# A change to a kernel

A Trainium2 kernel in Tile. Each change is traced through the code before it is run; then its result is given, and at the end why.

## The inputs

From the reference program:

~~~python
D_MODEL = 1024
BATCH = 1
SEQ = 256
DEPTH = 1
ATT_HEAD_DIM = 128
ATT_HEADS = 8
ATT_WIDTH = ATT_HEADS * ATT_HEAD_DIM
MOBA_BLOCK = 256
MOBA_TOPK = 3
MOBA_QCHUNK = 64
REL_BUCKETS = 32
REL_MAX_DIST = 2048
MLSTM_HEADS = 4
MLSTM_WIDTH = D_MODEL
MLSTM_HEAD_DIM = MLSTM_WIDTH // MLSTM_HEADS
MLSTM_CHUNK = 64
QKV_BLOCK = 4
CONV_WIDTH = 4
MIX_WIDTH = ATT_WIDTH + MLSTM_WIDTH
IN_COLS = 4 * ATT_WIDTH + 2 * MLSTM_WIDTH
RMS_EPS = 1e-6
LN_EPS = 1e-5
kernel_name = "hymba_moba_mlstm_sandwich"
_first_inputs = setup_inputs
_narrow_inputs = setup_inputs
~~~

The reference program's inputs, by name, type and shape:

~~~text
x: float32 [1, 256, 1024]
rel_bias: float32 [32, 8]
g_pre: float32 [1, 1024]
g_post: float32 [1, 1024]
w_in: float32 [1, 1024, 6144]
conv_w: float32 [1, 4, 1024]
conv_b: float32 [1, 1024]
wq_m: float32 [1, 256, 4, 4]
wk_m: float32 [1, 256, 4, 4]
wv_m: float32 [1, 256, 4, 4]
w_if: float32 [1, 3072, 8]
b_if: float32 [1, 8]
mh_norm: float32 [1, 1024]
skip: float32 [1, 1024]
w_out: float32 [1, 2048, 1024]
~~~

## The kernel

This version passes the check below.

~~~python
import math
from contextlib import ExitStack
import numpy as np
import concourse.bass as bass
import concourse.tile as tile
from concourse import mybir
from concourse._compat import with_exitstack
F32 = mybir.dt.float32
F32R = mybir.dt.float32r
AF = mybir.ActivationFunctionType
OP = mybir.AluOpType
PSUM = bass.MemoryType.PSUM
DRAM = bass.MemoryType.DRAM
P = 128
D = 1024
S = 256
KT = D // P
AH = 8
MH = 4
EH = 256
NEG = -1.0e30
REL_BUCKETS = 32
REL_MAX_DIST = 2048
RMS_EPS = 1e-6
LN_EPS = 1e-5
WAKE = 11
VWAIT = 1
CONV = (1, 3, 4, 5)
GATES = 9
PBUF = 2
HEADS = 18
HSTEP = 2
ASTEP = 3
YOUNG = (28, 31)
TALL = 32 + MH
FIRST = ((23, 16, 22), (21, 17, 20), (12, 14, 18), (13, 15, 19),
         (8, 6, 10), (9, 7, 11), (2, 0, 4), (3, 1, 5))
def dram(ap, offset, dims):
    return bass.AP(tensor=ap.tensor, offset=ap.offset + offset, ap=[list(d) for d in dims])
@with_exitstack
def hybrid_layer(ctx, tc, x, xw, small, wide, bias_t, g_post, w_in, w_out, out):
    nc = tc.nc
    pe, act, dve, pool = nc.tensor, nc.scalar, nc.vector, nc.gpsimd
    cst = ctx.enter_context(tc.tile_pool(name="cst", bufs=1))
    def pad(n):
        cst.tile([P, n // 4], F32, name="pad%d" % n)
    wts = ctx.enter_context(tc.tile_pool(name="wts", bufs=3))
    wrk = ctx.enter_context(tc.tile_pool(name="wrk", bufs=2))
    psm = ctx.enter_context(tc.tile_pool(name="psm", bufs=8, space=PSUM))
    drm = ctx.enter_context(tc.tile_pool(name="drm", bufs=1, space=DRAM))
    ctx.enter_context(tc.manual_schedule())
    def bank(name):
        return psm.tile([P, 512], F32, tag="bank", name=name)
    def raw_tile(name):
        return wts.tile([P, 2048], F32, tag="raw", name=name)
    def half_kb(name, n):
        return wrk.tile([P, n], F32, tag="kb2", name=name, bufs=6)
    chunks = CHUNKS
    NIN = len(chunks)
    NALL = NIN + 8
    raws, his, los = {}, {}, {}
    def part_of(n, tag):
        o = 32 if n < NIN and chunks[n][:2] in (("v", 1), ("v", 2)) else 0
        return wts.tile([P, 2048 + 64], F32R, tag=tag, name="%s%d" % (tag, n))[:, o:o + 2048]
    def load_part(n, a, b):
        if n not in raws:
            raws[n] = raw_tile("raw%d" % n)
        src = dram(w_in, n * P * 2048 + a, [[2048, P], [1, b - a]]) if n < NIN else \
            dram(w_out, (n - NIN) * P * 2048 + a, [[2048, P], [1, b - a]])
        nc.sync.dma_start(raws[n][:, a:b], src)
    def load(n):
        if n < NALL:
            load_part(n, 0, 2048)
    def split_hi(n, i, parts=2):
        if n >= NALL:
            return
        if i == 0:
            his[n] = part_of(n, "hi")
        w = 2048 // parts
        sl = slice(i * w, (i + 1) * w)
        act.copy(his[n][:, sl], raws[n][:, sl])
    def split_lo(n, i, parts=2):
        if n >= NALL or n < 0:
            return
        if i == 0:
            los[n] = part_of(n, "lo")
        w = 2048 // parts
        sl = slice(i * w, (i + 1) * w)
        dve.tensor_tensor(los[n][:, sl], raws[n][:, sl], his[n][:, sl].bitcast(F32), OP.subtract)
    order = ORDER
    big = ctx.enter_context(tc.tile_pool(name="big", bufs=1))
    def big_pad(n, gaps=[]):
        gaps.append(n)
        big.tile([P, n // 4], F32, name="gap%d" % len(gaps))
    first = big.tile([P, 6144 + 8], F32, name="first")
    def third(i):
        return first[:, 2048 * i:2048 * (i + 1)].rearrange("p (k s) -> p k s", s=S)
    def block(part, k, n=1):
        o = 256 * FIRST[k][part]
        return first[:, o:o + 256 * n]
    def load_first(a, b):
        nc.sync.dma_start(first[:, a:b], dram(xw, a, [[6152, P], [1, b - a]]))
    sm = cst.tile([P, NSMALL], F32, name="sm")
    cols, wb, blk, sel, bif = (sm[:, o:o + n] for o, n in SMALL)
    wb = wb.rearrange("p (i t o) -> p i t o", i=3, o=4)
    for a, b in ((5632, 6152), (5120, 5632), (4096, 5120), (3072, 4096), (1536, 3072), (0, 1536)):
        load_first(a, b)
    load(2)
    nc.sync.dma_start(sm, small)
    ones = cst.tile([P, 256], F32, name="ones")
    pad(384)
    pad(32)
    dve.memset(ones, 1.0)
    hhi = cst.tile([P, KT, S], F32R, name="hhi")
    hlo = cst.tile([P, KT, S], F32R, name="hlo")
    ident = cst.tile([P, P], F32, name="ident")
    pool.affine_select(ident, ones[:, 0:P], pattern=[[1, P]], compare_op=OP.is_equal, fill=0.0,
                       base=0, channel_multiplier=-1)
    nhalf = cst.tile([P, 2], F32, name="nhalf")
    pool.memset(nhalf, -0.5)
    wake = wrk.tile([P, 2], F32, name="wake")
    act.activation(wake, ones[:, 0:2], AF.Silu)
    def stay_awake(n):
        wk = bank("wake")
        one = nc.const_aps.tensor(1.0, [P, P])
        for _ in range(n):
            pe.matmul(wk[:, 0:P], one, one, start=True, stop=True)
    stay_awake(WAKE)
    gcol = first[:, 6144:]
    xc = third(1)
    big_pad(96)
    sq = big.tile([P, 4, 2, S], F32, tag="ym0", name="sq")
    big_pad(192)
    part = big.tile([P, S], F32, tag="ym1v", name="part")
    def rms_squares(q):
        xq = first[:, 5120:6144].rearrange("p (i t s) -> p i t s", i=2, t=2)[:, :, 0, :] \
            if q == 0 else block(2, 2 * q, 2).rearrange("p (k s) -> p k s", s=S)
        act.activation(sq[:, q], xq, AF.Square)
    def rms_add(q):
        dve.tensor_tensor(sq[:, 0], sq[:, 0], sq[:, q], OP.add)
    def scale_and_split(q):
        if q == 0:
            for n in range(2):
                his[n] = part_of(n, "hi")
                los[n] = part_of(n, "lo")
        def scale(k):
            act.activation(hhi[:, k, :], block(2, k), AF.Copy, scale=gcol[:, k:k + 1])
            dve.scalar_tensor_tensor(hlo[:, k, :], block(2, k), gcol[:, k:k + 1],
                                     hhi[:, k, :].bitcast(F32), op0=OP.mult, op1=OP.subtract)
        def split(n, k, blocks):
            sl, w = slice(256 * k, 256 * (k + blocks)), block(n, k, blocks)
            act.copy(his[n][:, sl], w)
            dve.tensor_tensor(los[n][:, sl], w, his[n][:, sl].bitcast(F32), OP.subtract)
        k = 2 * q
        if q == 0:
            for i in range(2):
                scale(i)
                split(0, i, 1)
        else:
            scale(k)
            scale(k + 1)
            split(0, k, 2)
        split(1, k, 2)
    rcol = cst.tile([P, 2], F32, name="rcol")
    rbc = cst.tile([P, S], F32, name="rbc")
    def rms_sums():
        ss = bank("ss")
        for t in range(2):
            pe.matmul(ss[:, 2 * t:2 * t + 2], part[:, t * P:(t + 1) * P], ones[:, 0:2],
                      start=True, stop=True)
        return ss
    def rms_root(ss):
        dve.tensor_scalar(rcol, ss[:, 0:4].rearrange("p (t i) -> p t i", i=2)[:, :, 0], 1.0 / D,
                          RMS_EPS, op0=OP.mult, op1=OP.add)
        pool.tensor_tensor(rcol, rcol, nhalf, OP.pow)
    def rms_diag():
        dg = half_kb("dg", S)
        for t in range(2):
            dve.tensor_scalar(dg[:, t * P:(t + 1) * P], ident, rcol[:, t:t + 1], None, op0=OP.mult)
        return dg
    def rms_spread(dg):
        rp = bank("rp")
        pe.matmul(rp[:, 0:S], ones[:, 0:P], dg, start=True, stop=True)
        dve.tensor_copy(rbc, rp[:, 0:S])
    wgt = cst.tile([P, 16, 32], F32, name="wgt")
    bd = big.tile([P, 16, P], F32R, tag="ym0", name="bd").bitcast(F32)
    bda, bdv = bd[:, 0:8, :], bd[:, 8:16, :]
    bias = None
    big_pad(224)
    xma = big.tile([P, 6, S + 3], F32, tag="xm", name="xma")
    big_pad(192)
    xms = xma, big.tile([P, 2, S + 3], F32, tag="xmv", name="xmb")
    def xm(f, n=1):
        t, f = (xms[0], f) if f < 6 else (xms[1], f - 6)
        return t[:, f, :] if n == 1 else t[:, f:f + n, :]
    big_pad(32)
    v1h = big.tile([P, 2, MH, EH + 2], F32R, tag="v1", name="v1h")
    v1l = big.tile([P, 2, MH, EH + 2], F32R, name="v1l")
    big_pad(32)
    tmp = big.tile([P, 1288], F32, tag="ym1", name="tmp")
    tmpv = big.tile([P, 576], F32, tag="ym1v", name="tmpv")
    big_pad(64)
    wkr = tmp[:, 0:128]
    wifr = tmp[:, 128:896].rearrange("p (i n) -> p i n", i=3)
    nc.sync.dma_start(tmp[:, 0:896], wide)
    load(3)
    load(4)
    def setup_early():
        for t in xms:
            pool.memset(t[:, :, 0:3], 0.0)
        for v, one in ((v1h, 1.0), (v1l, 0.0)):
            v = v.bitcast(F32)
            pool.memset(v[:, :, :, EH:EH + 1], one)
            pool.memset(v[:, :, :, EH + 1:], 0.0)
        pool.memset(wgt, 0.0)
    def setup():
        qk = half_kb("qk", 128).rearrange("p (t j o) -> p t j o", j=4, o=4)
        dve.tensor_tensor(qk, wb[:, 0].unsqueeze(2).to_broadcast([P, 8, 4, 4]),
                          wkr.rearrange("p (t j o) -> p t j o", j=4, o=4), OP.mult)
        aqk = cst.tile([P, 8, 4], F32, name="aqk")
        dve.tensor_reduce(aqk, qk, axis=mybir.AxisListType.X, op=OP.add)
        dve.tensor_scalar(aqk, aqk, EH ** -0.5, None, op0=OP.mult)
        for t in range(8):
            for dst, src in ((bda, aqk), (bdv, wb[:, 2])):
                pool.tensor_tensor(dst[:, t, :].rearrange("p (m j) -> p m j", j=4),
                                   src[:, t, :].unsqueeze(1).to_broadcast([P, 32, 4]),
                                   blk.unsqueeze(2).to_broadcast([P, 32, 4]), OP.mult)
        yield 1
        weff = tmpv[:, 384:576].rearrange("p (i t g) -> p i t g", i=3, g=8)
        for i in range(3):
            wf = half_kb("wf", 256).rearrange("p (t g o) -> p t g o", g=8, o=4)
            dve.tensor_tensor(wf, wb[:, i].unsqueeze(2).to_broadcast([P, 8, 8, 4]),
                              wifr[:, i].rearrange("p (t o g) -> p t g o", g=8, o=4), OP.mult)
            dve.tensor_reduce(weff[:, i], wf, axis=mybir.AxisListType.X, op=OP.add)
            yield 1
        dve.tensor_tensor(wgt[:, 0:8, 0:8], weff[:, 0], weff[:, 1], OP.add)
        dve.tensor_copy(wgt[:, 8:16, 0:8], weff[:, 2])
    side = []
    def spawn(gen, at):
        side.append([at, gen])
    def run_side(slot):
        for item in side[::-1 if slot in YOUNG or slot >= 2 * NIN else 1]:
            if item[0] <= slot:
                wait = next(item[1], None)
                if wait is None:
                    side.remove(item)
                else:
                    item[0] = slot + wait
    ymh = yml = None
    dl = cst.tile([P, MH, 384], F32, name="dl")
    gc = cst.tile([P, 4, MH], F32, name="gc")
    qp = u = None
    def conv(c, ps):
        dve.tensor_tensor(xm(2 * c, 2)[:, :, 3:], ps, rb2, OP.mult)
        yield CONV[c]
        cv = half_kb("cv", 512).rearrange("p (i n) -> p i n", n=S)
        for i in range(2):
            f = 2 * c + i
            act.activation(cv[:, i], xm(f)[:, 0:S], AF.Copy, scale=cols[:, 8 + f:9 + f])
        yield 1
        for i in range(2):
            f = 2 * c + i
            for j in range(1, 4):
                dve.scalar_tensor_tensor(cv[:, i], xm(f)[:, j:j + S],
                                         cols[:, 8 + 8 * j + f:9 + 8 * j + f], cv[:, i],
                                         op0=OP.mult, op1=OP.add)
            yield 1
            act.activation(xc[:, f, :], cv[:, i], AF.Silu, bias=cols[:, 40 + f:41 + f])
        yield VWAIT
        vps = bank("vps").rearrange("p (t n) -> p t n", n=EH)
        places = [(t, i) for t in range(2) for i in range(2)]
        for t, i in places[::-1] if c == 1 else places:
            f = 2 * c + i
            pe.matmul(vps[:, t, i * P:(i + 1) * P], xm(f)[:, 3 + t * P:3 + (t + 1) * P],
                      bdv[:, f, :], start=True, stop=True)
        act.copy(v1h[:, :, c, 0:EH], vps)
        yield 1
        dve.tensor_tensor(v1l[:, :, c, 0:EH], vps, v1h[:, :, c, 0:EH].bitcast(F32), OP.subtract)
        qps = bank("qps").rearrange("p (a n) -> p a n", n=S)
        for i in range(2):
            pe.matmul(qps[:, i, :], bda[:, 2 * c + i, :], xc[:, 2 * c + i, :], start=True, stop=True)
        act.copy(qp[:, 2 * c:2 * c + 2, :], qps)
    pad(512)
    def row(name):
        return cst.tile([MH, S], F32, name=name)
    def gates():
        gp = bank("gp")
        for n in range(16):
            g = n % 4
            rhs = xc[:, n, :] if n < 8 else xm(n - 8)[:, 3:]
            pe.matmul(gp[32 * g:32 * g + 32, 0:S], wgt[:, n, :], rhs, start=n < 4, stop=n >= 12,
                      tile_position=(0, 32 * g))
        gsb = half_kb("gsb", S)
        act.copy(gsb, gp[:, 0:S])
        yield 1
        gif = bank("gif")
        pe.matmul(gif[0:TALL, 0:S], sel, gsb, start=True, stop=True)
        fb, lf, fc, ar = [row(n) for n in ("fb", "lf", "fc", "ar")]
        mx, gd = lf, fb
        dve.tensor_scalar(fb, gif[32:TALL, 0:S], bif[32:TALL, 1:2], None, op0=OP.add)
        dve.scalar_tensor_tensor(lf, fb, -1.0, fb, op0=OP.mult, op1=OP.min)
        yield 1
        act.activation(lf, lf, AF.Exp)
        act.activation(lf, lf, AF.Ln, bias=1.0)
        yield 1
        dve.scalar_tensor_tensor(lf, fb, 0.0, lf, op0=OP.min, op1=OP.subtract)
        dve.tensor_tensor_scan(fc, ones[0:MH, :], lf, 0.0, OP.mult, OP.add)
        dve.scalar_tensor_tensor(ar, gif[0:MH, 0:S], bif[0:MH, 0:1], fc, op0=OP.add, op1=OP.subtract)
        dve.tensor_tensor_scan(mx, ones[0:MH, :], ar, 0.0, OP.mult, OP.max)
        dve.tensor_tensor(fb, fc, mx, OP.add)
        dve.tensor_scalar(mx, mx, -1.0, None, op0=OP.mult)
        yield 1
        act.activation(gd, fb, AF.Exp, scale=-1.0)
        mdr = drm.tile([MH, S], F32, name="mdr")
        nc.gpsimd.dma_start(mdr, mx)
        nc.gpsimd.dma_start(dl[:, :, 0:S], dram(mdr, 0, [[0, P], [S, MH], [1, S]]))
        nc.gpsimd.dma_start(dl[:, :, S:], dram(mdr, P, [[0, P], [S, MH], [1, P]]))
        for o in (0, S):
            pool.affine_select(dl[:, :, o:o + P], dl[:, :, o:o + P], pattern=[[0, MH], [1, P]],
                               compare_op=OP.is_ge, fill=NEG, base=0, channel_multiplier=-1)
        yield 1
        cp = bank("cp")
        for i, (src, t) in enumerate(((ar, 0), (ar, 1), (gd, 0), (gd, 1))):
            pe.transpose(cp[:, 4 * i:4 * i + 4], src[:, t * P:(t + 1) * P], ident[0:MH, 0:MH])
        dve.tensor_copy(gc, cp[:, 0:16].rearrange("p (a h) -> p a h", h=MH))
    def mlstm_head(h):
        act.activation(dl[:, h, 0:S], dl[:, h, 0:S], AF.Exp, bias=gc[:, 0, h:h + 1])
        act.activation(dl[:, h, S:], dl[:, h, S:], AF.Exp, bias=gc[:, 1, h:h + 1])
        yield 1
        sp = bank("sp")
        for i in range(2):
            f = 2 * h + i
            pe.matmul(sp[:, 0:S], xc[:, f, 0:P], qp[:, f, :], start=i == 0, stop=i == 1)
        for i in range(2):
            f = 2 * h + i
            pe.matmul(sp[:, S:384], xc[:, f, P:], qp[:, f, P:], start=i == 0, stop=i == 1)
        g = half_kb("gmat", 384)
        dve.tensor_tensor(g, sp[:, 0:384], dl[:, h, :], OP.mult)
        yield 1
        gh = wrk.tile([P, 2, 384], F32R, name="gsplit", bufs=PBUF)
        act.copy(gh[:, 0], g)
        yield 1
        dve.tensor_tensor(gh[:, 1], g, gh[:, 0].bitcast(F32), OP.subtract)
        yield 1
        st = wrk.tile([P, 2, 6], F32, name="st")
        mv = wrk.tile([P, 2, 2], F32, name="mv")
        den = wrk.tile([P, 2], F32, name="den")
        nps = []
        for t in range(2):
            n = bank("nps")
            for i, (a, b) in enumerate(((0, v1h), (1, v1h), (0, v1l))):
                for s in range(t + 1):
                    o = S if s else t * P
                    pe.matmul(n[:, 0:EH + 2], gh[:, a, o:o + P], b[:, s, h, :],
                              start=i == 0 and s == 0, stop=i == 2 and s == t)
            nps.append(n)
        for t in range(2):
            dve.bn_stats(st[:, t, :], nps[t][:, 0:EH])
            dve.tensor_copy(den[:, t:t + 1], nps[t][:, EH:EH + 1])
            dve.bn_aggr(mv[:, t, :], st[:, t, :])
        al = wrk.tile([P, 2], F32, name="al")
        dve.scalar_tensor_tensor(al, den, -1.0, gc[:, 2:4, h], op0=OP.mult, op1=OP.max)
        dve.tensor_tensor(al, al, den, OP.max)
        dve.scalar_tensor_tensor(al, al, LN_EPS, al, op0=OP.mult, op1=OP.mult)
        dve.tensor_tensor(al, al, mv[:, :, 1], OP.add)
        pool.tensor_tensor(al, al, nhalf, OP.pow)
        be = wrk.tile([P, 2], F32, name="be")
        dve.scalar_tensor_tensor(be, mv[:, :, 0], -1.0, al, op0=OP.mult, op1=OP.mult)
        yield 1
        hn = wrk.tile([P, 2, EH], F32, name="hn", bufs=1)
        for t in range(2):
            act.activation(hn[:, t, :], nps[t][:, 0:EH], AF.Identity, bias=be[:, t:t + 1],
                           scale=al[:, t:t + 1])
        for e in range(2):
            f = 2 * h + e
            pool.tensor_scalar(u[:, f, :], xc[:, f, :], cols[:, 56 + f:57 + f], None, op0=OP.mult)
        yield 1
        ht = bank("ht").rearrange("p (e n) -> p e n", n=S)
        for e in range(2):
            for t in range(2):
                pe.transpose(ht[:, e, t * P:(t + 1) * P], hn[:, t, e * P:(e + 1) * P], ident)
        for e in range(2):
            f = 2 * h + e
            dve.scalar_tensor_tensor(u[:, f, :], ht[:, e, :], cols[:, 48 + f:49 + f], u[:, f, :],
                                     op0=OP.mult, op1=OP.add)
    gs, yah = {}, {}
    yal = cst.tile([P, 8, S], F32R, name="yal")
    pad(64)
    ym = {}
    gq = {}
    rb2 = rbc.unsqueeze(1).to_broadcast([P, 2, S])
    def attend(h):
        g, v0 = gq[h // 2]
        qt, kt, v1 = g[0], g[1], g[2]
        i = h % 2
        sp = bank("as")
        pe.matmul(sp[:, 0:S], qt[:, i, P:], kt[:, i, :], start=True, stop=True)
        pe.matmul(sp[:, S:384], qt[:, i, 0:P], kt[:, i, 0:P], start=True, stop=True)
        e = half_kb("ae", 384)
        mn = wrk.tile([P, 2], F32, name="amn")
        rs = wrk.tile([P, 2], F32, name="ars")
        parts = ((0, 0, S), (1, S, 384))
        for a, o, z in parts:
            dve.tensor_tensor_reduce(e[:, o:z], sp[:, o:z], bias[:, h, S - (z - o):], -1.0, 3.0e38,
                                     OP.add, OP.min, mn[:, a:a + 1])
        yield 1
        for a, o, z in parts:
            act.activation(e[:, o:z], e[:, o:z], AF.Exp, scale=-1.0, bias=mn[:, a:a + 1],
                           accum_out=rs[:, a:a + 1])
        yield 1
        dve.reciprocal(rs, rs)
        for a, o, z in parts:
            dve.tensor_scalar(e[:, o:z], e[:, o:z], rs[:, a:a + 1], None, op0=OP.mult)
        yield 1
        tp = bank("atp")
        for n, o in enumerate((S, 0, P)):
            pe.transpose(tp[:, n * P:(n + 1) * P], e[:, o:o + P], ident)
        pt = wrk.tile([P, 2, S], F32R, tag="gsplit", name="apt", bufs=PBUF)
        p1 = half_kb("ap1", P)
        act.copy(pt[:, 0], tp[:, 0:S])
        act.copy(p1, tp[:, S:384])
        yield 1
        dve.tensor_tensor(pt[:, 1], tp[:, 0:S], pt[:, 0].bitcast(F32), OP.subtract)
        yield 1
        op = bank("ao")
        vs = slice(i * P, (i + 1) * P)
        for n, (a, b) in enumerate(((0, 0), (1, 0), (0, 1))):
            pe.matmul(op[:, 0:S], v0[:, a, vs], pt[:, b], start=n == 0, stop=False)
        pe.matmul(op[:, P:S], v1[:, vs], p1, start=False, stop=True)
        y = half_kb("ay", S)
        dve.tensor_tensor(y, op[:, 0:S], gs[h], OP.mult)
        yield 1
        yah[h] = big.tile([P, S], F32R, tag="ya%d" % h, name="yah")
        act.copy(yah[h], y)
        yield 1
        dve.tensor_tensor(yal[:, h, :], y, yah[h].bitcast(F32), OP.subtract)
    def gate_a(c, ps):
        g = half_kb("g", 512).rearrange("p (a n) -> p a n", n=S)
        dve.tensor_tensor(g, ps, rb2, OP.mult)
        yield 1
        for i in range(2):
            h = 2 * c + i
            gs[h] = big.tile([P, S], F32, tag="ya%d" % h, name="gs")
            act.activation(gs[h], g[:, i], AF.Silu)
    def gate_z(c, ps):
        if c == 0:
            ym["h"] = big.tile([P, 8, S], F32R, tag="v1", name="ymh")
            ym["l"] = big.tile([P, 8, S], F32R, tag="ym0", name="yml")
        z = half_kb("zs", 512).rearrange("p (a n) -> p a n", n=S)
        dve.tensor_tensor(z, ps, rb2, OP.mult)
        yield 1
        act.activation(z, z, AF.Silu)
        f = slice(2 * c, 2 * c + 2)
        yield 1
        dve.tensor_tensor(z, z, u[:, f, :], OP.mult)
        yield 1
        act.copy(ym["h"][:, f, :], z)
        yield 1
        dve.tensor_tensor(ym["l"][:, f, :], z, ym["h"][:, f, :].bitcast(F32), OP.subtract)
    def evacuate(n, ps, slot):
        kind, c, _ = chunks[n]
        if kind == "m":
            spawn(conv(c, ps), slot)
            if c == 3:
                spawn(gates(), slot + GATES)
                for h in range(MH):
                    spawn(mlstm_head(h), slot + HEADS + HSTEP * h)
        elif kind == "z":
            spawn(gate_z(c, ps), slot)
        else:
            if kind == "g":
                spawn(gate_a(c, ps), slot)
            elif kind == "q":
                tag = ("ym1", "xm")[c % 2]
                g = big.tile([P, 5 * S + 8], F32, tag=tag, name="qkv")
                gq[c] = ([g[:, o:o + 2 * S].rearrange("p (i s) -> p i s", s=S) for o in (0, 2 * S)] +
                         [g[:, 4 * S + 8:]], big.tile([P, 2, S], F32R, tag=tag + "v", name="v0"))
                dve.scalar_tensor_tensor(gq[c][0][0], ps, P ** -0.5, rb2, op0=OP.mult, op1=OP.mult)
            elif kind == "k":
                dve.tensor_tensor(gq[c][0][1], ps, rb2, OP.mult)
            else:
                g, v = gq[c]
                act.activation(v[:, 0], ps[:, 0], AF.Copy, scale=rcol[:, 0:1])
                act.activation(g[2], ps[:, 1], AF.Copy, scale=rcol[:, 1:2])
                dve.scalar_tensor_tensor(v[:, 1], ps[:, 0], rcol[:, 0:1], v[:, 0].bitcast(F32),
                                         op0=OP.mult, op1=OP.subtract)
                spawn(attend(2 * c), slot + 1)
                spawn(attend(2 * c + 1), slot + ASTEP)
    def project(ps, n, m, ks, first, last):
        hi = his[n].rearrange("p (k c) -> p k c", c=256)
        lo = los[n].rearrange("p (k c) -> p k c", c=256)
        pairs = ((hi, hhi), (hi, hlo), (lo, hhi))
        for j in ks:
            wt, ht = pairs[j]
            for k in range(KT):
                a, b = wt[:, k, m * P:(m + 1) * P], ht[:, k, :]
                if chunks[n][0] == "v":
                    a, b = ht[:, k, m * P:(m + 1) * P], wt[:, k, :]
                pe.matmul(ps[:, m, :], a, b, start=first and j == ks[0] and k == 0,
                          stop=last and j == ks[-1] and k == KT - 1)
    def project_group(ps, n, q):
        hi = his[n].rearrange("p (k c) -> p k c", c=256)
        lo = los[n].rearrange("p (k c) -> p k c", c=256)
        pairs = ((hi, hhi), (hi, hlo), (lo, hhi))
        todo = [(j, k) for j in range(3) for k in (2 * q, 2 * q + 1)]
        if n == q == 0:
            todo.sort(key=lambda t: t[1])
        for j, k in todo:
            wt, ht = pairs[j]
            for i in range(2):
                pe.matmul(ps[:, i, :], wt[:, k, i * P:(i + 1) * P], ht[:, k, :],
                          start=k == 0 and i == 0 and j == 0,
                          stop=k == 7 and i == 1 and j == 2, skip_group_check=True)
    def split_next(n, m):
        split_hi(n + 2, m)
        if m == 0:
            split_lo(n + 1, 1)
        else:
            split_lo(n + 2, 0)
        if m == 0:
            load(n + 4)
    setup_early()
    def proj_bank():
        return bank("proj").rearrange("p (m n) -> p m n", n=S)
    done = [(n, proj_bank()) for n in range(2)]
    for q in range(4):
        scale_and_split(q)
        for n, ps in done:
            project_group(ps, n, q)
    for i in range(2):
        split_hi(2, i)
        split_lo(2, i)
    for q in range(4):
        rms_squares(q)
        if q:
            rms_add(q)
    dve.tensor_tensor(part, sq[:, 0, 0], sq[:, 0, 1], OP.add)
    slot = 4
    spawn(setup(), slot + 2)
    for n in range(2, NIN):
        ps = proj_bank()
        for m in range(2):
            if n == 2 and m == 0:
                project(ps, n, m, (0, 1, 2), True, True)
                split_hi(3, 0)
                split_hi(3, 1)
                split_lo(3, 0)
                load(5)
            elif n == 2:
                project(ps, n, m, (0,), True, False)
                rms_root(rms_sums())
                dg = rms_diag()
                project(ps, n, m, (1, 2), False, True)
                split_lo(3, 1)
                split_hi(4, 0)
                split_hi(4, 1)
                split_lo(4, 0)
                load(6)
            elif n == 3 and m == 0:
                project(ps, n, m, (0,), True, False)
                rms_spread(dg)
                qp = u = third(0)
                for _ in range(2):
                    evacuate(*done.pop(0), slot)
                run_side(slot)
                project(ps, n, m, (1, 2), False, True)
                split_next(n, m)
            else:
                while done:
                    evacuate(*done.pop(0), slot)
                run_side(slot)
                project(ps, n, m, (0, 1, 2), True, True)
                split_next(n, m)
            slot += 1
        done.append((n, ps))
        if n == 2:
            bias = third(2)
            nc.sync.dma_start(bias, bias_t.rearrange("p (h k) -> p h k", k=S))
    pieces = ((0, 0, 512), (0, 512, 512), (1, 0, 512), (1, 512, 256), (1, 768, 256))
    acc = []
    def multiply_out(j, p):
        n = NIN + j
        t, c, w = pieces[p]
        for i in range(2):
            f = (order[j] + i) % 8
            yh, yl = (yah[f], yal[:, f]) if order[j] < 8 else (ym["h"][:, f], ym["l"][:, f])
            for q, (yt, wt) in enumerate(((yh, his[n]), (yl, his[n]), (yh, los[n]))):
                for o in range(0, w, S):
                    pe.matmul(acc[p][:, o:o + S], yt[:, t * P:(t + 1) * P],
                              wt[:, i * D + c + o:i * D + c + o + S],
                              start=j == 0 and i == 0 and q == 0 and o == 0,
                              stop=j == 7 and i == 1 and q == 2 and o + S == w,
                              skip_group_check=True)
    steps = [(((j,), (0, 1)), ((j,), (2, 3, 4))) for j in range(6)]
    steps += [(((6,), (0, 1)), ((7,), (0, 1))), (((6, 7), (2,)), ((6, 7), (3, 4)))]
    xr = go = None
    def finish(p, first, last):
        t, c, w = pieces[p]
        a = acc[p][:, 0:w]
        sq = half_kb("sq", 512)
        act.activation(sq[:, 0:w], a, AF.Square, accum_out=ss[t][:, p:p + 1])
        if last:
            act.activation(rt[t], ss[t][:, p:p + 1], AF.Sqrt, bias=ms[t], scale=1.0 / D)
        else:
            dve.tensor_scalar(ms[t], ss[t][:, p:p + 1], 1.0 / D, RMS_EPS if first else ms[t],
                              op0=OP.mult, op1=OP.add)
        dve.tensor_tensor(ob[:, t, c:c + w], a, go[:, c:c + w], OP.mult)
        if last:
            dve.reciprocal(ms[t], rt[t])
    def store(t, c, w, queue):
        o = ob[:, t, c:c + w]
        dve.scalar_tensor_tensor(o, o, ms[t], xr[:, t, c:c + w], op0=OP.mult, op1=OP.add)
        queue.dma_start(dram(out, t * P * D + c, [[D, P], [1, w]]), o)
    ss = [wrk.tile([P, 8], F32, name="oss") for _ in range(2)]
    ms = [wrk.tile([P, 1], F32, name="oms") for _ in range(2)]
    rt = [s[:, 7:8] for s in ss]
    for j in range(8):
        for m in range(2):
            while done:
                evacuate(*done.pop(0), slot)
            run_side(slot)
            if not acc:
                acc = [bank("acc%d" % p) for p in range(5)]
            js, ps = steps[j][m]
            for p in ps:
                for jj in js:
                    multiply_out(jj, p)
                if j == 7 and m == 0:
                    finish(0, True, False)
                    finish(1, False, True)
                    store(0, 0, 512, nc.sync)
                    store(0, 512, 512, nc.sync)
                elif j == 7:
                    finish(p - 1, p == 3, False)
            split_next(NIN + j, m)
            slot += 1
        if j == 3:
            xr = first[:, 2048:4096].rearrange("p (t d) -> p t d", d=D)
            nc.sync.dma_start(xr, dram(x, 0, [[D, P], [P * D, 2], [1, D]]))
            go = big.tile([P, D], F32, tag="ym1", name="go")
            nc.sync.dma_start(go[:, 0:D], dram(g_post, 0, [[0, P], [1, D]]))
            ob = first[:, 0:2048].rearrange("p (t d) -> p t d", d=D)
    assert not side
    finish(4, False, True)
    store(1, 0, 384, nc.sync)
    store(1, 384, 384, nc.scalar)
    store(1, 768, 256, nc.sync)
CHUNKS = [("m", c, 4 * D + 256 * c) for c in range(4)]
CHUNKS += [("g", c, 3 * D + 256 * c) for c in range(4)]
for _pr in range(4):
    if _pr == 3:
        CHUNKS += [("z", c, 5 * D + 256 * c) for c in range(4)]
    CHUNKS += [(kind, _pr, base + 256 * _pr) for kind, base in (("q", 0), ("k", D), ("v", 2 * D))]
ORDER = [8, 10, 12, 14, 0, 2, 4, 6]
SMALL = ((0, 64), (64, 96), (160, 32), (192, 36), (228, 2))
NSMALL = 232
_OUT = ((1, S, D), "float32")
def _distance_buckets():
    half = REL_BUCKETS // 2
    to = np.full(384, -1)
    for n in range(256):
        b = n
        if n >= half:
            b = half + int(math.log(n / half) / math.log(REL_MAX_DIST / half) * (REL_BUCKETS - half))
        to[n] = min(b, REL_BUCKETS - 1)
    return to[P + np.arange(P)[:, None] - np.arange(S)[None, :]]
def _layouts(x, rel_bias, g_pre, g_post, w_in, conv_w, conv_b, wq_m, wk_m, wv_m, w_if, b_if,
             mh_norm, skip, w_out):
    f32 = np.float32
    out = {"x": np.ascontiguousarray(x)}
    w = w_in.reshape(4, 2, P, 6 * D).transpose(2, 0, 1, 3)
    parts = [w[:, :, :, c:c + 256].reshape(P, 8, 256) for _, _, c in CHUNKS[0:2]]
    parts.append(x.reshape(S, 8, P).transpose(2, 1, 0))
    xw = np.empty((P, 6152), f32)
    for k, places in enumerate(FIRST):
        for part, i in zip(parts, places):
            xw[:, 256 * i:256 * (i + 1)] = part[:, k]
    xw[:, 6144:] = g_pre.reshape(8, P).T
    out["xw"] = xw
    small = np.zeros((P, NSMALL), f32)
    small[:, 8:40] = conv_w.reshape(32, P).T
    small[:, 40:48] = conv_b.reshape(8, P).T
    small[:, 48:56] = mh_norm.reshape(8, P).T
    small[:, 56:64] = skip.reshape(8, P).T
    for i, w in enumerate((wq_m, wk_m, wv_m)):
        small[:, 64 + 32 * i:96 + 32 * i] = w.reshape(8, P, 4).transpose(1, 0, 2).reshape(P, 32)
    small[:, 160:192] = np.arange(P)[:, None] // 4 == np.arange(32)[None, :]
    for i in range(2):
        small[:, 192 + 32 * i:196 + 32 * i] = \
            np.arange(P)[:, None] % 32 == 4 * i + np.arange(4)[None, :]
        small[32 * i:32 * i + MH, 228 + i] = b_if.reshape(2, MH)[i]
    out["small"] = small
    wide = np.empty((P, 896), f32)
    of = np.arange(P) // 4
    wide[:, 0:128] = wk_m.reshape(8, 32, 16).transpose(1, 0, 2).reshape(32, 128)[of]
    wide[:, 128:] = w_if.reshape(24, 32, 32).transpose(1, 0, 2).reshape(32, 768)[of]
    out["wide"] = wide
    rows = np.concatenate([rel_bias, np.full((1, AH), NEG, f32)])
    out["bias"] = rows[_distance_buckets()].transpose(0, 2, 1).reshape(P, AH * S).astype(f32)
    out["g_post"] = np.ascontiguousarray(g_post)
    w = w_in.reshape(KT, P, 6 * D)
    out["w_in"] = np.stack([w[:, :, c:c + 256].transpose(1, 0, 2).reshape(P, 2048)
                            for _, _, c in CHUNKS])
    w = w_out.reshape(16, P, D)
    out["w_out"] = np.stack([w[j:j + 2].transpose(1, 0, 2).reshape(P, 2048) for j in ORDER])
    return out
def kernel(**inputs):
    import concourse.bacc as _bacc
    import concourse.tile as _tile
    from concourse.bass_utils import run_bass_kernel_spmd as _run
    nc = _bacc.Bacc("TRN2", target_bir_lowering=False, num_devices=1)
    arrays, args = {}, []
    for name, a in _layouts(**{k: np.asarray(v) for k, v in inputs.items()}).items():
        a = np.ascontiguousarray(a)
        arrays["in_%s_dram" % name] = a
        args.append(nc.dram_tensor("in_%s_dram" % name, a.shape, mybir.dt.from_np(a.dtype),
                                   kind="ExternalInput").ap())
    args.append(nc.dram_tensor("out_0_dram", _OUT[0], F32, kind="ExternalOutput").ap())
    with _tile.TileContext(nc) as tc:
        hybrid_layer(tc, *args)
    r = _run(nc, [arrays], core_ids=[0])
    return r.results[0]["out_0_dram"]
~~~

## The check

Each version is built for the chip and then run in the instruction-level simulator with its race detector on. The run must end, and the outputs must be finite and agree with the reference within bounds. A version can fail by a data race, a semaphore race, a deadlock, NaN or inf, wrong values, a read of memory that it has not written, or a refusal by the build. The simulator fills memory that was never written with NaN and refuses most reads of bytes that still belong to an earlier tile. Tile gives a tile its slot at its first write; tiles of one tag take their slots in the order in which the code first writes them, while other ready work may be reordered; a deadlock over slots is found when the kernel is built. The race detector takes semaphore waits and drains, with what follows from them, as order. Queue order serves between TensorE's matmuls and transposes, except in the row-tile case below; on another engine it does not order a compute instruction's write after an earlier compute instruction's read, whatever the distance. It also counts as data races, when nothing orders them, two engines on one PSUM bank and 32-partition quadrant, reads included; two matmuls from different row tiles of one tiling mode into one bank and quadrant; and two Pool instructions in which different Q7 cores both read or both write the same 16 partitions, the cores being counted from each operand's start partition. A wait on an engine's compute instruction covers its earlier compute instructions. Most reads of SBUF or PSUM bytes last written under another tensor's name are refused, padding included.

## Change 1, to the kernel above

~~~diff
--- before.py
+++ after.py
@@ -30,7 +30,7 @@
 PBUF = 2
 HEADS = 18
 HSTEP = 2
-ASTEP = 3
+ASTEP = 1
 YOUNG = (28, 31)
 TALL = 32 + MH
 FIRST = ((23, 16, 22), (21, 17, 20), (12, 14, 18), (13, 15, 19),
~~~

### Trace

1. The single hunk sets `ASTEP` from 3 to 1. Its one use is `spawn(attend(2 * c + 1), slot + ASTEP)`. No shape, index or buffer count changes; the odd attention head now starts two slots earlier. That moves its claims on tags `bank` (8), `kb2` (6), `gsplit` (`PBUF = 2`), `amn` and `ars` (2 each), and `ya%d`.

2. Slot numbers. `slot = 4` at n = 2 with two slots per chunk, so chunk n runs in slots 2n and 2n+1. For n ≥ 3 its evacuation comes at slot 2n+2. In `CHUNKS`, m is 0..3, g is 4..7, then q, k, v repeat: the v chunks are n = 10, 13, 16 and, after four z chunks, 23. They evacuate at slots 22, 28, 34 and 48. Heads 0 and 1 formerly started at 23 and 25; now both start at 23. Heads 2 and 3 formerly started at 29 and 31; now both at 29. The later pairs start at 35 and 49.

3. Stages of `attend` started at s: score and `mn` at s; exp at s+1; normalise at s+2; transposes and first write of `pt` at s+3; `pt[:, 1]` at s+4; last read of `pt` (the `op` matmuls) at s+5; `yah` at s+6; `yal` at s+7. All yields are 1.

4. Do `amn` and `ars` overflow? Two heads hold two `mn` from s to s+1 and two `rs` from s+1 to s+2. The next pair is at least six slots later, so two buffers hold both.

5. Does early `yah` overtake `gs[h]`? Stage s+5 reads `gs[h]` in `dve.tensor_tensor(y, op[:, 0:S], gs[h], OP.mult)` before the new tile of tag `ya%d` is written at s+6. Each h has its own tag, so the pairs do not interfere.

6. Who else takes `gsplit`? `mlstm_head` does: `gh = wrk.tile([P, 2, 384], F32R, name="gsplit", bufs=PBUF)`; its tag defaults to the tile's name, and the budget of two is shared with `apt`. Chunk n = 3 evacuates at slot 8, so heads are spawned at 8 + 18 + 2h = 26, 28, 30, 32. For start t, `gh[:, 0]` is written at t+2, `gh[:, 1]` at t+3, and the matmuls read it at t+4.

7. First trip, slots 26 to 30. At 26 `pt` of heads 0 and 1 take both buffers, last read at 28. At 28 mLSTM head 0 writes its `gh`. Slot 28 is in `YOUNG`, so the list runs backwards: the attention heads' s+5 stages are issued before `gh`. The buffer is free by then. At 30 mLSTM head 1 takes the other buffer; also free.

8. Middle trip, slot 32, which is not in `YOUNG` and is below 48, so the list runs in spawn order: mLSTM heads (spawned at 8) before attention heads 2 and 3 (spawned at 28). mLSTM head 1 reads its `gh` for the last time (28+4). mLSTM head 2 writes its `gh` (30+2), taking the buffer that head 0 released at 30. Attention head 2 (29+3) writes `pt`, taking the buffer that mLSTM head 1 has just finished with. Attention head 3, now also at 29+3, writes a third tile in the same slot.

9. Is there a buffer for that third tile? The two holders are mLSTM head 2's `gh`, still to be written at 33 and read at 34, and attention head 2's `pt`, still to be read at 34. Both releases depend on instructions issued after `act.copy(pt[:, 0], tp[:, 0:S])` of head 3. Under `tc.manual_schedule()` the written order is kept.

10. Could the later readers run anyway while ScalarE waits? TensorE reaches slot 34 only through the projections of slots 32 and 33, whose weights come from `split_hi` copies on ScalarE issued behind the blocked copy. The wait closes into a cycle, and a slot deadlock is found when the kernel is built.

11. Cross-check with the old value: head 3 wrote `pt` at 34, after mLSTM head 2's last read and attention head 2's s+5 stage, both earlier in that slot's list; mLSTM head 3's `gh` took the other buffer. Two buffers exactly sufficed there, which supports the count.

12. Remaining places: `kb2` and `bank` also become more crowded. Any overflow there would be the same kind of failure, so it does not alter the ranking.

13. Weighing: the third `gsplit` tile at slot 32 is independent of timing and met during the build, before any race or value could show. The forecast is a deadlock over tile slots.

Verdict before the run: it deadlocks (chance of passing: 4 in 100).

### Result

The version deadlocked.

~~~text
DeadlockException: Deadlock detected!
Tile apt_1538 (needed by I-1540, InstTensorCopy from kernel.py::420) is waiting for a slot of tag 'gsplit' of pool 'wrk' (bufs=2); all of that tag's slots are held by apt_1530, gsplit_1522.
Tile raw21_1695 (needed by I-1696, InstDMACopy from kernel.py::70) is waiting for a slot of tag 'raw' of pool 'wts' (bufs=3); all of that tag's slots are held by raw18_1311, raw19_1437, raw20_1569.
If the tiles on a line above must be live at the same time, raise bufs= for their tag or give some of them another tag.
  line 719, in kernel: with _tile.TileContext(nc) as tc:
~~~

## Trying a fix

Step 9 found this fault. I-1540 is attention head 3's first write, of `apt_1538`; `apt_1530` is head 2's tile, `gsplit_1522` mLSTM head 2's. The waiting load of `raw21_1695` follows from it. A repair must keep mLSTM tiles out of slots 32 to 34, where the paired attention heads hold both buffers.

~~~diff
--- before.py
+++ after.py
@@ -29,6 +29,5 @@
 GATES = 9
 PBUF = 2
-HEADS = 18
-HSTEP = 2
+HEADS = (18, 20, 25, 26)
 ASTEP = 1
 YOUNG = (28, 31)
@@ -465,5 +464,5 @@
                 spawn(gates(), slot + GATES)
                 for h in range(MH):
-                    spawn(mlstm_head(h), slot + HEADS + HSTEP * h)
+                    spawn(mlstm_head(h), slot + HEADS[h])
         elif kind == "z":
             spawn(gate_z(c, ps), slot)
~~~

mLSTM heads 2 and 3 now start at 33 and 34: they write `gsplit` at 35 and 36 and read it last at 37 and 38, the latter ahead of the next attention pair's writes. `ymh` takes tag `v1` only at 39, and `u` is ready before 42 and 44. The tightest point is `kb2` at slot 35, with exactly six live tiles; `hn` also turns over within slot 39. No memory is added, so a pass is likely. Chance of passing: 88 in 100.

The patched version passed the check.

The run confirms that moving mLSTM heads 2 and 3 ends the deadlock; the patched version was not run on a chip. It cures the fault for the check and keeps `ASTEP = 1`. Both heads start later, by three and two slots. "must keep mLSTM tiles out of slots 32 to 34" is too strong: mLSTM head 1 still reads its tile at 32, and another tag could also serve.

## Why change 1 failed

The deciding rule, that a tile holds its slot until its last use, shows in the code and the message. `apt` and `gsplit` share one tag with `PBUF = 2`. Before the change `ASTEP = 3` kept attention head 3's first write at slot 34, after the last reads of mLSTM head 2's and attention head 2's tiles in that slot's list. Likely, the cycle closes through head 1's `hn` activations of slot 33, which lie behind the stopped ScalarE copy, and its `ht` transposes, which lead TensorE's work in slot 34.

On a chip. The build stops while the instructions are being ordered, so no program exists and nothing reaches a chip.

The trace in hindsight. Steps 6 to 9 decided it. Step 10 is false in "the projections of slots 32 and 33, whose weights come from `split_hi` copies on ScalarE issued behind the blocked copy". Those slots are chunk 16, whose `hi` halves are copied in slots 28 and 29 and whose `lo` halves follow in 29 and 30, all earlier. The likely link is `hn` at 33 to `ht` at 34. Step 12 left `kb2` and `bank` uncounted; the patched version passed with the attention heads still paired, so neither tag overflows there.

To carry over. When a change moves the start of one of several interleaved generators, list per slot every holder of each shared tag, including tiles of other generators, and count them against `bufs`. To close the cycle, name the blocked engine's next output that the releasing engine needs first.
